# A change to a kernel

A Trainium2 kernel in raw Bass. Each change is traced through the code before it is run; then its result is given, and at the end why.

## The inputs

From the reference program:

~~~python
D_MODEL = 2048
BATCH = 1
SEQ = 256
DEPTH = 1
D_CONV = D_MODEL // 2
CONV_GROUPS = 16
CONV_WIDTH = 3
D_ATTN = D_MODEL - D_CONV
N_HEADS = 8
HEAD_DIM = D_ATTN // N_HEADS
D_MIX = D_CONV + D_ATTN
D_IN = 4 * D_CONV + 4 * D_ATTN
MOBA_BLOCK = 256
MOBA_TOPK = 3
Q_CHUNK = 64
EPS = 1e-6
CTX_LEN = 256
GRID_W = 64
HEAD_DIM_2 = 64
N_Q_HEADS = D_MODEL // (2 * HEAD_DIM_2)
N_KV_HEADS = N_Q_HEADS // 4
ATTN_WIDTH = N_Q_HEADS * HEAD_DIM_2
KV_WIDTH = N_KV_HEADS * HEAD_DIM_2
POOL_WINDOWS = (2, 4, 8, 16)
POOL_GROUPS = len(POOL_WINDOWS)
POOL_WIDTH = D_MODEL - ATTN_WIDTH
POOL_GROUP_DIM = POOL_WIDTH // POOL_GROUPS
MIX_WIDTH = ATTN_WIDTH + POOL_WIDTH
IN_WIDTH = ATTN_WIDTH + 2 * KV_WIDTH + POOL_WIDTH
D_FF = 4 * D_MODEL
WINDOW = 128
BLOCK = 128
ROPE_BASE = 10000.0
N_MOD = 6
NEG_INF = -1e30
_drawn_inputs = setup_inputs
def setup_inputs(seed=0):
    out = dict(first_inputs(seed))
    for name, value in second_inputs(seed + 1).items():
        if name != "x":
            out[name + "_2"] = value
    return out
def setup_inputs(seed=0):
    import zlib
    import numpy as np
    out = dict(_drawn_inputs(seed))
    spreads = {}
    factors = {'ctx_2': 4.045,
     'norm_attn_w_2': 8.0,
     'norm_mlp_w_2': 7.36,
     'attn_sink_2': 8.0,
     'pool_scale_2': 3.065,
     'final_norm_w_2': 2.915}
    for name, (base, spread) in spreads.items():
        noise = np.random.default_rng([zlib.crc32(name.encode()), seed]).standard_normal(out[name].shape)
        drawn = base * np.exp(spread * noise) if base else spread * noise
        out[name] = __import__('jax').numpy.asarray(drawn.astype(out[name].dtype))
    for name, factor in factors.items():
        out[name] = (out[name] * factor).astype(out[name].dtype)
    return out
~~~

## The kernel

This version passes the check below. Parts that the changes do not touch are left out, as marked.

~~~python
from contextlib import ExitStack, contextmanager
import numpy as np
import concourse.bass as bass
from concourse import mybir
ALU = mybir.AluOpType
ACT = mybir.ActivationFunctionType
AX = mybir.AxisListType
F32 = mybir.dt.float32
F32R = mybir.dt.float32r
BF16 = mybir.dt.bfloat16
P = 128
T = 256
D = 2048
KT = D // P
# ... lines 15 to 18 left out
HEADS = 8
CONV_TILES = 8
UNITS_IN, UNITS_OUT = 64, 16
UNITS_KV, UNITS_Q, UNITS_U = 8, 8, 8
MLP_GROUPS = 4
U_OUT1 = UNITS_IN
U_KV = U_OUT1 + UNITS_OUT
U_Q = U_KV + UNITS_KV
U_POOL = U_Q + UNITS_Q
U_OUT2 = U_POOL + UNITS_U
U_MLP = U_OUT2 + UNITS_OUT
UNITS = U_MLP + MLP_GROUPS * 2 * KT
RING = 4
WINDOWS = (2, 4, 8, 16)
PAD = 8
# ... lines 34 to 41 left out
ADA_TILES = 96
SH_A, SC_A, G_A, SH_M, SC_M, G_M = range(0, ADA_TILES, KT)
LAPS = {
# ... lines 45 to 47 left out
    "act q": {"p_turned": 4, "p_copied": 4, "hi_done": 4, "values": 2, "nt_hi": 2, "tile": 2, "es_ready": 2, "probs_ready": 8},
    "act w_out_2": {"sqs": 4, "sq_ready": 4, "hi_done": 8},
# ... lines 50 to 57 stand in the diff
    "dve up": {"seq": 2, "lo_done": 4, "nt": 2, "inB": 2},
    "dve down": {"lo_done": 4},
    "dve last down": {"seq": 2, "lo_done": 4, "sqs": 2, "sq_added": 2},
}
class Turns:
    def __init__(self):
        self.base, self.i, self.per, self.local = {}, None, {}, {}
    def value(self, name, back=0):
# ... lines 66 to 77 left out
    def lap(self, eng, n, name):
        self._close()
        per = LAPS.get(name, {})
        with eng.Fori(0, n) as i:
            self.i, self.per = i, per
            yield i
        assert self.local == per, (name, self.local)
        for name, count in per.items():
            self.base[name] = self.base.get(name, 0) + n * count
        self.i, self.per, self.local = None, {}, {}
def program(nc, t_in, out):
    with ExitStack() as ctx:
        def sb(name, shape, dt=F32):
            return ctx.enter_context(nc.sbuf_tensor(name, shape, dt))
        def sem(name):
            return ctx.enter_context(nc.semaphore(name))
        resid = sb("resid", [P, KT, T])
        actA = sb("actA", [P, KT, 2 * T], F32R)
        actB = sb("actB", [P, KT, 2 * T], F32R)
        raw = sb("raw", [P, RING, HALF])
        hi = sb("hi", [P, RING, HALF], F32R)
        lo = sb("lo", [P, RING, HALF], F32R)
        ada_raw = sb("ada_raw", [P, 2, 4, 512])
        vec = sb("vec", [P, NVEC])
        adav = sb("adav", [P, 2, ADA_TILES])
        scale_a = sb("scale_a", [P, 2, KT])
        scale_m = sb("scale_m", [P, KT])
        ident = sb("ident", [P, P])
        ones = sb("ones", [P, P])
# ... lines 107 to 112 stand in the diff
        ms = sb("ms", [P, 4])
        rr = sb("rr", [P, 4])
        neg_half = sb("neg_half", [P, 4])
        sqsum = sb("sqsum", [P, T])
        t4 = sb("t4", [P, 4, T])
# ... lines 118 to 123 stand in the diff
        qg, kn, ze = (W[:, i * T:(i + 1) * T] for i in range(4, 7))
        Vt1 = W[:, 1792:2048]
# ... lines 126 to 136 left out
        with nc.sbuf_tensor("x_tok", [P, 2, D], F32) as x_tok, nc.sbuf_tensor("ctx_tok", [P, 2, D], F32) as ctx_tok:
            pass
        with nc.sbuf_tensor("mix1", [P, 4, 8, T], F32) as mix1:
            pass
        y_attn, z_attn, y_conv, z_conv = (mix1[:, i] for i in range(4))
        with nc.sbuf_tensor("actC", [P, KT, 2 * T], F32R) as actC:
            pass
        with nc.sbuf_tensor("blk2", [P, 8192], F32) as blk2:
# ... lines 145 to 157 left out
        ADA = ctx.enter_context(nc.psum_tensor("ADA", [P, 512], F32))
        M = ctx.enter_context(nc.psum_tensor("M", [P, 512], F32))
        S = [ctx.enter_context(nc.psum_tensor(f"S{i}", [P, 512], F32)) for i in range(4)]
# ... lines 161 to 166 stand in the diff
        tok_in, ctxtok_in, resid_in, pool_in, blk2_in = (
            sem(n) for n in ("tok_in", "ctxtok_in", "resid_in", "pool_in", "blk2_in"))
        raw_full = [sem(f"raw_full{i}") for i in range(RING)]
        ada_full = [sem(f"ada_full{i}") for i in range(2)]
        ctx_full = [sem(f"ctx_full{i}") for i in range(4)]
        hi_done = sem("hi_done")
        lo_done = sem("lo_done")
        w_used = sem("w_used")
# ... lines 175 to 180 stand in the diff
        sum_ready = sem("sum_ready")
        sum_taken = sem("sum_taken")
        sq_added = sem("sq_added")
        x_new = sem("x_new")
        c_exp, es_ready = sem("c_exp"), sem("es_ready")
        ms_ready = sem("ms_ready")
        rstd_ready = sem("rstd_ready")
        diag_ready = sem("diag_ready")
        bc_ready = sem("bc_ready")
        nt_ready = sem("nt_ready")
        nt_hi = sem("nt_hi")
        inA, inB, inC = sem("inA"), sem("inB"), sem("inC")
        c_ready, scale_ready = sem("c_ready"), sem("scale_ready")
        const_ready = sem("const_ready")
        scores_ready, negmax_ready, probs_ready, probs_scaled = (sem(n) for n in (
# ... lines 196 to 199 left out
        qk_ready, z_exp, z_used = sem("qk_ready"), sem("z_exp"), sem("z_used")
# ... lines 201 to 206 left out
        block = ctx.enter_context(nc.Block())
        @block.sync
        def _(sp):
            stream, ada_w = t_in["stream"], t_in["w_ada"]
            def weight(slot, n, first=False):
                row = n if isinstance(n, int) else sp.snap(n)
                if not first:
                    free = n - 3 if isinstance(n, int) else sp.snap(n - 3)
# ... lines 215 to 227 stand in the diff
            sp.dma_start(maskb[:], t_in["masks"]).then_inc(small_in, 16)
            sp.dma_start(resid[:], t_in["xT"]).then_inc(resid_in, 16)
# ... lines 230 to 263 stand in the diff
            sp.wait_ge(out_sent, 64)
        def one(i, add=0):
            return slice(i + add, i + add + 1) if isinstance(i, int) else bass.ds(i + add if add else i, 1)
        class At:
            def __init__(self, base, per=0, i=0):
                self.base, self.per, self.i = base, per, i
            def unit(self, j, add=0, times=1):
                v = (self.base + j) * times + add
                return v if isinstance(self.i, int) and not self.i else self.i * (self.per * times) + v
            def loads(self, j, half):
                v = self.base // 2 + 2 + (2 * j + half) // 4
                return v if isinstance(self.i, int) and not self.i else self.i * (self.per // 2) + v
        @block.gpsimd
        def _(pool):
# ... lines 278 to 294 left out
            with pool.Fori(0, 3) as i:
                for s in range(4):
                    pool.wait_ge(inC, i * 4 + s + 1)
                    pool.dma_start(ctx_raw[:, s:s + 1], t_in["ctxT"][:, bass.ds(i * 4 + 4 + s, 1)]).then_inc(ctx_full[s], 16)
            power(13)
            pool.wait_ge(w_used, 2 * U_KV + 8)
            pool.dma_start(inv_count, t_in["inv_count"]).then_inc(blk2_in, 16)
# ... lines 302 to 308 stand in the diff
            power(15)
        @block.tensor
        def _(pe):
            turn = Turns()
            def half_unit(at, j, half, x, ready=None, ready_base=0):
                slot = (2 * j + half) % RING
                pe.wait_ge(lo_done, at.unit(j, 1 + half, 2))
                if half == 0 and not (isinstance(at.i, int) and at.base + j < 2):
                    pe.wait_ge(evac_done, at.unit(j, -1))
                bank = G[j % 2][:, 0:T]
                for n in range(KT // 2):
                    k = half * KT // 2 + n
                    if ready is not None:
                        pe.wait_ge(ready, ready_base + k + 1)
                    cols = slice(n * P, (n + 1) * P)
                    pe.matmul(bank, hi[:, slot, cols], x[:, k, 0:T], start=(k == 0), stop=False, skip_group_check=True)
                    pe.matmul(bank, lo[:, slot, cols], x[:, k, 0:T], start=False, stop=False, skip_group_check=True)
                    m = pe.matmul(bank, hi[:, slot, cols], x[:, k, T:2 * T], start=False, stop=(k == KT - 1),
                                  skip_group_check=True)
                m.then_inc(w_used, 1)
            def unit(at, j, x, ready=None, ready_base=0, ada=None):
                half_unit(at, j, 0, x, ready, ready_base)
                if ada is not None:
                    if ada % KT == 0 and ada > 0:
                        ada_turn()
                    else:
                        ada_rows(ada)
                half_unit(at, j, 1, x, ready, ready_base)
                if ada is not None and ada % KT == 0 and ada > 0:
                    ada_rows(ada)
            def ada_rows(n):
                block, k = divmod(n, KT)
                if n == 0:
# ... lines 342 to 350 stand in the diff
                pe.wait_ge(ada_copied, turn.next("block"))
                for m in range(4):
# ... lines 353 to 358 stand in the diff
                n = turn.next("sum", 1)
                if not (isinstance(n, int) and n == 0):
                    pe.wait_ge(sum_taken, n)
                for c, x in enumerate(tiles):
                    m = pe.matmul(SUMS[:, c:c + 1], x, ones[:, 0:1], start=(c == 0), stop=(c == len(tiles) - 1),
                                  skip_group_check=True)
# ... lines 365 to 368 left out
            def head_scores():
# ... lines 370 to 373 left out
                pe.matmul(S[0][:, T:3 * P], maskb[:, 0], maskb[:, 1], start=False, stop=True,
                          skip_group_check=True).then_inc(scores_ready, 1)
# ... lines 376 to 382 left out
            def head_values():
# ... lines 384 to 386 left out
                pe.matmul(S[3][:, P:T], Vt1[:, P:T], PT1[:, T:3 * P], start=False, stop=True,
                          skip_group_check=True).then_inc(head_ready, 1)
            ss0 = [sq[:, 0, 0:P], sq[:, 0, P:T]]
            ss1 = [sq[:, 1, 0:P], sq[:, 1, P:T]]
# ... lines 391 to 422 stand in the diff
                if tail:
                    broadcast()
# ... lines 425 to 429 left out
                    broadcast(CTX_BC)
            for h in range(CONV_TILES):
# ... lines 432 to 438 stand in the diff
                token_sums(ssum, wait_sq=False)
            def turn_values(y, evacuated, copied):
                pe.wait_ge(evac_done, evacuated)
                pe.wait_ge(v_copied, copied)
                pe.transpose(S[2][:, 0:P], y[:, 0:P], ident[:])
                pe.transpose(S[2][:, P:T], y[:, P:T], ident[:]).then_inc(v_turned, 1)
            def rotate(y, evacuated):
                pe.wait_ge(evac_done, evacuated)
                n = turn.next("rot", 1)
                if not (isinstance(n, int) and n == 0):
# ... lines 449 to 462 stand in the diff
            turn_values(y2[:, 1], U_KV + 4, 9)
            unit(at, 5, actA)
# ... lines 465 to 490 left out
            def tile_values(s):
# ... lines 492 to 495 left out
                pe.wait_ge(rope_done, turn.value("rot"))
                for k in range(4):
                    v = V2 if k < 2 else Vc
                    for h in range(2):
                        g = 128 * s + 64 * h
# ... lines 501 to 507 stand in the diff
                if last:
# ... lines 509 to 517 stand in the diff
                    tile_scores(1 - s)
            turn.base["scaled"] = HEADS
# ... lines 520 to 540 stand in the diff
                if g == 0:
                    pe.wait_ge(pool_in, 16)
                else:
                    pe.wait_ge(inB, KT + 8 + 2 * g)
# ... lines 545 to 568 left out
            for g in range(MLP_GROUPS):
                base = U_MLP + 2 * KT * g
                pair_units(8, base, actA, inA if g == 0 else None, 2 * KT)
# ... lines 572 to 577 stand in the diff
        def _(act):
            turn = Turns()
            def own(event):
                act.wait_ge(event, turn.next(event.name))
            def copy(dst, src):
                return act.activation(dst, src, ACT.Copy)
            def split(at, j, half=1):
                slot = (2 * j + half) % RING
                act.wait_ge(raw_full[slot], at.loads(j, half) * 16)
                act.wait_ge(w_used, at.unit(j, 1 + half, 2))
                copy(hi[:, slot], raw[:, slot]).then_inc(hi_done, 1)
                own(hi_done)
            def evacuated(at, j):
                act.wait_ge(evac_done, at.unit(j, 1))
# ... lines 592 to 597 left out
            def ada_copy(block):
                act.wait_ge(ada_used, (block + 1) * KT)
                copy(adas, ADA[:]).then_inc(ada_copied, 1)
                own(ada_copied)
# ... lines 602 to 710 left out
            act.wait_ge(ctxtok_in, 16)
            for t in range(2):
# ... lines 713 to 729 stand in the diff
            def square(at, j, src):
                n = turn.next("sqs")
                evacuated(at, j)
                act.wait_ge(sq_added, n)
                act.activation(src[0], src[1], ACT.Square).then_inc(sq_ready, 1)
                own(sq_ready)
            def out_body(at, i, ctx_too):
                for j in range(4):
                    u = bass.ds(i * 4 + j, 1)
                    split(at, j, 0)
                    if ctx_too:
# ... lines 741 to 750 stand in the diff
                own(v_copied)
            at = At(U_KV)
# ... lines 753 to 804 left out
            with turn.lap(act, 3, "act q") as i:
                at = At(U_Q + 2, 2, i)
                slot(at, 0, y2[:, 0], True, True, bass.ds(i, 1), roped=i * 2 + 3)
                slot(at, 1, y2[:, 1], True, True, bass.ds(i + 4, 1), roped=i * 2 + 4)
# ... lines 809 to 815 stand in the diff
                for m in range(2):
                    high(actB[:, 8 + 2 * g + m, 0:T], t4[:, m])
# ... lines 818 to 852 left out
        def _(dve):
            turn = Turns()
            turn.base[sq_added.name] = 2
            def own(event):
                dve.wait_ge(event, turn.next(event.name))
            BC3 = BC.rearrange("p (a t) -> p a t", a=1)
            CTX_BC3 = CTX_BC.rearrange("p (a t) -> p a t", a=1)
            def seq(ins):
                ins.then_inc(dve_seq, 1)
                dve.wait_ge(dve_seq, turn.next("seq"))
            def tt(dst, a, b, op):
                return dve.tensor_tensor(dst, a, b, op)
            def split(at, j, half=1):
                slot = (2 * j + half) % RING
                dve.wait_ge(hi_done, at.unit(j, 5 + half, 2))
                tt(lo[:, slot], raw[:, slot], hi[:, slot], ALU.subtract).then_inc(lo_done, 1)
                own(lo_done)
# ... lines 870 to 873 left out
            def evacuated(at, j):
                dve.wait_ge(evac_done, at.unit(j, 1))
            def low(dst_hi, dst_lo, src, done):
                dve.wait_ge(nt_hi, turn.next("nt"))
                tt(dst_lo, src, dst_hi, ALU.subtract).then_inc(done, 1)
                own(done)
# ... lines 880 to 896 left out
            def norm_tiles(first, n, gain, shift, src=resid):
                for k in range(first, first + n):
                    ins = dve.scalar_tensor_tensor(t4[:, k % 4], src[:, k], gain(k), BC, ALU.mult, ALU.mult)
# ... lines 900 to 908 left out
            def col(name, k=0, n=1):
                a = VEC[name]
                return vec[:, a + k:a + k + n] if isinstance(k, int) else vec[:, bass.ds(k + a, n)]
            def silu(dst):
                dve.wait_ge(z_exp, turn.next("z"))
                seq(dve.tensor_scalar(ze, ze, 1.0, None, ALU.add))
# ... lines 915 to 922 stand in the diff
                    ins = tt(adav[:, r, tiles].rearrange("p (m g) -> p m g", m=4), both[:, r],
# ... lines 924 to 929 stand in the diff
                seq(dve.reduce_max(sm[:, 1:2], S[0][:, P:3 * P], AX.X))
                dve.scalar_tensor_tensor(sm[:, 2:4], sm[:, 0:2], -1.0, sm[:, 4:6], ALU.mult, ALU.mult).then_inc(negmax_ready, 1)
                own(negmax_ready)
            def head_scale():
                dve.wait_ge(probs_ready, turn.value("head"))
                seq(dve.reciprocal(sm[:, 8:10], sm[:, 6:8]))
# ... lines 936 to 952 stand in the diff
                dve.wait_ge(sum_taken, turn.value("sum"))
                mean_square(sm[:, 36:40], HD1, 4)
# ... lines 955 to 959 left out
                dve.wait_ge(bc_ready, turn.value("norm"))
                dve.scalar_tensor_tensor(kn, yk, col("k_gain"), BC, ALU.mult, ALU.mult).then_inc(qk_ready, 1)
                own(qk_ready)
                split(at, 3)
# ... lines 964 to 978 stand in the diff
                split(at, 0)
                if i is not None:
# ... lines 981 to 984 left out
                evacuated(at, 1)
                tt(upad[:, 2:2 + T], yk, yq, ALU.mult)
# ... lines 987 to 992 stand in the diff
                seq(dve.scalar_tensor_tensor(qg, upad[:, 1:1 + T], cw[:, 1:2], qg, ALU.mult, ALU.add))
                seq(dve.scalar_tensor_tensor(qg, upad[:, 2:2 + T], cw[:, 2:3], qg, ALU.mult, ALU.add))
                y = y_conv[:, one(j)]
                tt(y, qg.rearrange("p (a t) -> p a t", a=1), yv.rearrange("p (a t) -> p a t", a=1), ALU.mult).then_inc(x_new, 1)
# ... lines 997 to 1001 left out
                if tail:
                    take_sums(ss[:, 4:6], SUMS[:, 0:2])
                    dve.wait_ge(sum_taken, turn.value("sum"))
# ... lines 1005 to 1010 stand in the diff
            dve.wait_ge(small_in, 96)
# ... lines 1012 to 1022 left out
            for r in range(2):
                tt(cpad[:, :, 6 + r], col("c", KT * r, KT), sm[:, KT * r:KT * (r + 1)], ALU.mult).then_inc(c_ready, 1)
                own(c_ready)
            dve.wait_ge(resid_in, 16)
# ... lines 1027 to 1052 stand in the diff
            mean_square(ss[:, 6:8], CONV_TILES * P)
            diagonal(0)
            dve.wait_ge(bc_ready, turn.value("norm"))
            for b in range(4):
                for k in (2 * b, 2 * b + 1):
                    u, m = k % 2, 1 + k % 2
                    seq(dve.scalar_tensor_tensor(t4[:, 3 * u], y_conv[:, k], col("conv_gain", k), BC, ALU.mult, ALU.mult))
                    tt(t4[:, m], t4[:, 3 * u], z_conv[:, k], ALU.mult).then_inc(nt_ready, 1)
                    own(nt_ready)
                for k in (2 * b, 2 * b + 1):
                    low(actB[:, 8 + k, 0:T], actB[:, 8 + k, T:2 * T], t4[:, 1 + k % 2], inB)
            def add_squares(s):
# ... lines 1065 to 1076 stand in the diff
                    dve.tensor_scalar(t4[:, 3:4], t4[:, 2:3], adav[:, 1, u], None,
                                      ALU.add).then_inc(nt_ready, 1)
                    own(nt_ready)
# ... lines 1080 to 1086 stand in the diff
            dve.wait_ge(sum_taken, turn.value("sum"))
            mean_square(ss[:, 8:10], D)
            seq(dve.memset(sqsum[:], 0.0))
            at = At(U_KV)
            def scaled_rope(y, dst, done=None):
# ... lines 1092 to 1095 left out
                dve.wait_ge(rope_done, turn.value("rot"))
                ins = tt(dst, t2a, t2b, ALU.add)
                if done is not None:
                    ins.then_inc(done, 1)
# ... lines 1100 to 1107 stand in the diff
                    dve.wait_ge(bc_ready, turn.value("norm"))
                if n < 4:
# ... lines 1110 to 1131 left out
            def slot(at, s, before, last, sink=None, out_tile=None):
                split(at, s, 0)
                if before:
                    for t in range(2):
                        dve.wait_ge(p_turned, turn.next("p_turned") * 2 + HEADS)
                        dve.tensor_copy(turned[:, 1, :, t * P:(t + 1) * P],
                                        S[2 + t][:].rearrange("p (k t) -> p k t", k=4)).then_inc(p_copied2, 1)
                        own(p_copied2)
                if last:
                    scaled_rope(y2[:, 1 - s], qr, qr_ready)
                    seq(dve.tensor_copy(sm[:, 32:36], sinks[:, sink]))
                if before:
                    low(actB[:, out_tile, 0:T], actB[:, out_tile, T:2 * T], M[:, 0:T].rearrange("p (a t) -> p a t", a=1), inB)
                if last:
                    tile_softmax(1 - s)
                split(at, s)
                if last:
                    tile_scale()
# ... lines 1150 to 1153 left out
            with turn.lap(dve, 3, "dve q") as i:
                at = At(U_Q + 2, 2, i)
                slot(at, 0, True, True, bass.ds(i * 8 + 4, 4), bass.ds(i, 1))
                slot(at, 1, True, True, bass.ds(i * 8 + 8, 4), bass.ds(i + 4, 1))
            at = At(U_POOL)
# ... lines 1159 to 1165 stand in the diff
                if g:
                    dve.wait_ge(pool_ready, g)
                for m in range(2):
                    src, bufs, width, length = upad2[:, m], (wsA, wsB), 1, T + 2 * PAD
                    while width < w:
                        length -= width
                        dst = bufs[0]
                        seq(tt(dst[:, 0:length], src[:, 0:length], src[:, width:width + length], ALU.add))
                        src, bufs, width = dst, bufs[::-1], 2 * width
# ... lines 1175 to 1218 left out
            dve.wait_ge(scale_ready, 3)
            dve.wait_ge(bc_ready, turn.value("norm"))
            for b in range(4):
# ... lines 1222 to 1235 stand in the diff
                    if gate is None:
                        tt(acc[:, u], acc[:, u], summed(at, j), ALU.add).then_inc(evac_done, 1)
                    else:
                        seq(tt(t4[:, 2 + j:3 + j], acc[:, u], summed(at, j), ALU.add))
                        dve.scalar_tensor_tensor(resid[:, u], t4[:, 2 + j:3 + j], gate, resid[:, u], ALU.mult,
                                                 ALU.add).then_inc(evac_done, 1)
                    if splits:
                        split(at, j)
# ... lines 1244 to 1255 stand in the diff
                                 adav[:, 0, bass.ds(i * 2 + G_M + j, 1)])
                    for j in range(2):
# ... lines 1258 to 1316 left out
    up, down = a["w_mlp_up_2"][0], a["w_mlp_down_2"][0]
# ... lines 1318 to 1348 left out
~~~

## The check

Each version is built for the chip and then run in the instruction-level simulator with its race detector on. The run must end, and the outputs must be finite and agree with the reference within bounds. A version can fail by a data race, a semaphore race, a deadlock, NaN or inf, wrong values, a read of memory that it has not written, or a refusal by the build. The simulator fills memory that was never written with NaN and refuses most reads of bytes that still belong to an earlier tile.

## Change 1, to the kernel above

~~~diff
--- before.py
+++ after.py
@@ -50,8 +50,6 @@
     "act up": {"nt_hi": 2, "hi_done": 4},
     "act down": {"hi_done": 4},
     "act last down": {"hi_done": 4, "sqs": 2, "sq_ready": 2},
-    "dve heads": {"head": 1, "seq": 4, "negmax_ready": 1, "lo_done": 8, "probs_scaled": 1, "sum": 2, "sum_taken": 2, "ms_ready": 1, "norm": 1, "diag_ready": 1, "qk_ready": 1, "z": 1},
-    "dve conv": {"seq": 7, "nt_ready": 1, "lo_done": 8, "nt": 1, "inB": 1, "x_new": 1, "z": 1, "sum": 1, "sum_taken": 1},
     "dve w_out": {"seq": 4, "nt_ready": 4, "lo_done": 8, "nt": 4, "inC": 4, "sqs": 4, "sq_added": 4},
     "dve q": {"p_turned": 4, "p_copied2": 4, "rot": 2, "seq": 14, "rope_done": 2, "qr_ready": 2, "nt": 2, "inB": 2, "scores": 8, "negmax_ready": 2, "lo_done": 4, "tile": 2, "probs_scaled": 8},
     "dve w_out_2": {"lo_done": 8, "sqs": 4, "sq_added": 4},
@@ -107,6 +105,7 @@
         sel = sb("sel", [P, 2])
         sel8 = sb("sel8", [P, 8])
         cpad = sb("cpad", [P, KT, 38])
+        part = sb("part", [P, 512])
         maskb = sb("maskb", [P, 4, P], BF16)
         sinks = sb("sinks", [P, 32])
         ss = sb("ss", [P, 12])
@@ -118,6 +117,7 @@
         sq = sb("sq", [P, 2, T])
         sm = sb("sm", [P, 48])
         W = sb("W", [P, 4096])
+        part_m = W[:, 0:2048].rearrange("p (c n) -> p c n", c=4)
         diag, adas = W[:, 3328:3584], W[:, 3584:4096]
         ctx_raw = W[:, 0:1024].rearrange("p (s t) -> p s t", s=4)
         yq, yk, yv, yz = (W[:, i * T:(i + 1) * T] for i in range(4))
@@ -161,6 +161,8 @@
         BC = M[:, 0:T]
         SUMS = S[1][:, 3 * P:3 * P + 4]
         ROT = M[:, T:2 * T]
+        PART = M[:, T:T + 4]
+        PARTS = S[1][:, 0:KT]
         CTX_BC = S[3][:, T:2 * T]
         ORDER = (0, 2, 1, 3)
         small_in = sem("small_in")
@@ -175,6 +177,7 @@
         evac_done = sem("evac_done")
         ada_used = sem("ada_used")
         ada_copied = sem("ada_copied")
+        ada_taken, part_summed, part_added = sem("ada_taken"), sem("part_summed"), sem("part_added")
         ada_summed = sem("ada_summed")
         ada_added = sem("ada_added")
         sq_ready = sem("sq_ready")
@@ -215,13 +218,6 @@
                     sp.wait_ge(lo_done, free)
                 src = stream[row] if isinstance(row, int) else stream[bass.ds(row, 1)].rearrange("a p n -> (a p) n")
                 sp.dma_start(raw[:, slot, :], src).then_inc(raw_full[slot], 16)
-            def ada(n, slot, first=False):
-                row = n if isinstance(n, int) else sp.snap(n)
-                if not first:
-                    free = n - 1 if isinstance(n, int) else sp.snap(n - 1)
-                    sp.wait_ge(ada_used, free)
-                src = ada_w[row] if isinstance(row, int) else ada_w[bass.ds(row, 1)].rearrange("a p n -> (a p) n")
-                sp.dma_start(ada_raw[:, slot].rearrange("p k n -> p (k n)"), src).then_inc(ada_full[slot], 16)
             sp.dma_start(x_tok[:], t_in["x_tok"]).then_inc(tok_in, 16)
             for dst, name in ((vec, "vec"), (ident, "ident"), (ones, "ones"), (sel, "sel"), (sinks, "sinks")):
                 sp.dma_start(dst[:], t_in[name]).then_inc(small_in, 16)
@@ -230,34 +226,47 @@
             for s in range(RING):
                 weight(s, s, first=True)
             sp.dma_start(ctx_tok[:], t_in["ctx_tok"]).then_inc(ctxtok_in, 16)
+            def ada_load(row, slot, event=None, value=0):
+                if event is not None:
+                    sp.wait_ge(event, value if isinstance(value, int) else sp.snap(value))
+                src = ada_w[row] if isinstance(row, int) else ada_w[bass.ds(sp.snap(row), 1)].rearrange("a p n -> (a p) n")
+                sp.dma_start(ada_raw[:, slot].rearrange("p k n -> p (k n)"), src).then_inc(ada_full[slot], 16)
             for n in range(RING, 2 * RING):
                 weight(n % RING, n)
-            ada(0, 0, first=True)
-            ada(1, 1, first=True)
-            with sp.Fori(0, U_KV // 4) as i:
-                for j in range(4):
-                    ada(i * 4 + j + 2, j % 2)
-                    weight(2 * j % RING, i * 8 + 2 * j + 8)
-                    weight((2 * j + 1) % RING, i * 8 + 2 * j + 9)
+            ada_load(0, 0)
+            ada_load(2 * KT, 1)
+            for u in range(U_KV):
+                n = u // 2 + 1
+                if u < U_OUT1 - 2 and u % 2 == 0:
+                    ada_load(n, 0, ada_used, n)
+                elif u < U_OUT1 - 2:
+                    ada_load(2 * KT + n, 1, ada_taken, n)
+                elif u == U_OUT1 - 2:
+                    ada_load(4 * KT, 0, ada_used, 2 * KT)
+                elif u == U_OUT1 - 1:
+                    ada_load(4 * KT + 1, 1, ada_taken, 2 * KT)
+                elif u < U_KV - 2:
+                    e = u - U_OUT1 + 2
+                    ada_load(4 * KT + e, e % 2, ada_used, 2 * KT + e - 1)
+                weight(2 * u % RING, 2 * u + 8)
+                weight((2 * u + 1) % RING, 2 * u + 9)
             with sp.Fori(0, UNITS_KV * 2 // RING) as i:
                 for j in range(RING):
                     weight(j, i * RING + 2 * U_KV + 8 + j)
-            def q_lap(i, more):
-                ada(i * 4 + 82, 0)
-                ada(i * 4 + 83, 1)
-                weight(0, i * 4 + 2 * U_Q + 8)
-                weight(1, i * 4 + 2 * U_Q + 9)
-                if more:
-                    ada(i * 4 + 84, 0)
-                    ada(i * 4 + 85, 1)
-                weight(2, i * 4 + 2 * U_Q + 10)
-                weight(3, i * 4 + 2 * U_Q + 11)
-            with sp.Fori(0, 3) as i:
-                q_lap(i, True)
-            q_lap(3, False)
-            with sp.Fori(0, (2 * UNITS - 2 * U_POOL - 8) // RING) as i:
+            with sp.Fori(0, UNITS_KV * 2 // RING) as i:
                 for j in range(RING):
-                    weight(j, i * RING + 2 * U_POOL + 8 + j)
+                    weight(j, i * RING + 2 * U_KV + 8 + j)
+            with sp.Fori(0, (2 * U_MLP - 2 * U_Q - 8) // RING) as i:
+                for j in range(RING):
+                    weight(j, i * RING + 2 * U_Q + 8 + j)
+            sp.wait_ge(ada_used, 3 * KT)
+            with sp.Fori(0, KT) as i:
+                ada_load(i + 5 * KT, 1, ada_taken, i + 2 * KT)
+                for j in range(RING):
+                    weight(j, i * RING + 2 * U_MLP + j)
+            with sp.Fori(0, (2 * UNITS - 2 * U_MLP - 4 * KT) // RING) as i:
+                for j in range(RING):
+                    weight(j, i * RING + 2 * U_MLP + 4 * KT + j)
             for i in range(4):
                 sp.wait_ge(out_ready, 4 * i + 4)
                 sp.dma_start(out[:, 4 * i:4 * i + 4, :], resid[:, 4 * i:4 * i + 4, :]).then_inc(out_sent, 16)
@@ -302,7 +311,7 @@
             pool.dma_start(rope, t_in["rope"]).then_inc(blk2_in, 16)
             pool.dma_start(rot, t_in["rot"]).then_inc(blk2_in, 16)
             pool.memset(upad2, 0.0).then_inc(sink_ready, 1)
-            pool.wait_ge(ada_used, 96)
+            pool.wait_ge(ada_used, 3 * KT)
             pool.dma_start(pool_w, t_in["pool_w"]).then_inc(pool_in, 16)
             power(14)
             pool.memset(acc, 0.0).then_inc(acc_zero, 1)
@@ -342,9 +351,10 @@
                     pe.wait_ge(c_ready, 2)
                 elif k == 0:
                     pe.wait_ge(ada_added, block)
-                pe.wait_ge(ada_full[n % 2], 16 * (n // 2 + 1))
+                slot, load = (0, n + 1) if n < 2 * KT else (n % 2, 2 * KT + (n - 2 * KT) // 2 + 1)
+                pe.wait_ge(ada_full[slot], 16 * load)
                 for g in range(4):
-                    m = pe.matmul(ADA[32 * g:32 * g + 32, :], cpad[:, 4 * (k % 4) + g, 6 - 2 * (k // 4):38 - 2 * (k // 4)], ada_raw[:, n % 2, g, :],
+                    m = pe.matmul(ADA[32 * g:32 * g + 32, :], cpad[:, 4 * (k % 4) + g, 6 - 2 * (k // 4):38 - 2 * (k // 4)], ada_raw[:, slot, g, :],
                                   start=(k == 0), stop=(k == KT - 1), tile_position=(0, 32 * g), skip_group_check=True)
                 m.then_inc(ada_used, 1)
             def ada_turn():
@@ -353,6 +363,14 @@
                     x = pe.matmul(ADA[:, 8 * m:8 * m + 8], adas[:, m * P:(m + 1) * P], sel8[:], start=(m == 0), stop=(m == 3),
                                   skip_group_check=True)
                 x.then_inc(ada_summed, 1)
+            def part_sums(n):
+                pe.wait_ge(ada_taken, 4 * (n + 1))
+                if n:
+                    pe.wait_ge(part_added, n)
+                for m in range(4):
+                    x = pe.matmul(PART[:, m:m + 1], part[:, m * P:(m + 1) * P], ones[:, 0:1], start=(m == 0), stop=(m == 3),
+                                  skip_group_check=True)
+                x.then_inc(part_summed, 1)
             def token_sums(tiles, wait_sq=True):
                 if wait_sq:
                     pe.wait_ge(sq_ready, turn.next("sq"))
@@ -391,32 +409,37 @@
             ssum = [sqsum[:, 0:P], sqsum[:, P:T]]
             def head_body(h):
                 at, prev = At(4 * h), h > 0
-                unit(at, 0, actA, None if prev else inA, ada=4 * h)
+                unit(at, 0, actA, None if prev else inA, ada=2 * h)
                 if prev:
                     head_scores()
-                unit(at, 1, actA, ada=4 * h + 1)
+                if prev and h % 2 == 0:
+                    part_sums(h // 2 - 1)
+                unit(at, 1, actA)
                 if prev:
                     head_turn()
-                unit(at, 2, actA, ada=4 * h + 2)
+                unit(at, 2, actA, ada=2 * h + 1)
                 if prev:
                     head_values()
                 token_sums(ss0 + ss1)
-                unit(at, 3, actA, ada=4 * h + 3)
+                unit(at, 3, actA)
                 broadcast()
                 if prev:
                     token_sums(ss0)
             def conv_body(h):
                 at, tail = At(4 * h), h == HEADS
-                unit(at, 0, actA, ada=4 * h)
+                unit(at, 0, actA, ada=2 * h)
                 if tail:
                     head_scores()
-                unit(at, 1, actA, ada=4 * h + 1)
+                unit(at, 1, actA)
+                if h % 2 == 0:
+                    pe.wait_ge(inB, h - HEADS)
+                    part_sums(h // 2 - 1)
                 if tail:
                     head_turn()
-                unit(at, 2, actA, ada=4 * h + 2)
+                unit(at, 2, actA, ada=2 * h + 1)
                 if tail:
                     head_values()
-                unit(at, 3, actA, ada=4 * h + 3)
+                unit(at, 3, actA)
                 if tail:
                     token_sums(ss0)
                 token_sums(ss1)
@@ -432,7 +455,9 @@
                 conv_body(HEADS + h)
             broadcast()
             for n in range(UNITS_OUT):
-                unit(At(U_OUT1), n, actB, inB, ada=U_OUT1 + n)
+                unit(At(U_OUT1), n, actB, inB, ada=2 * KT + n)
+                if n == 1:
+                    part_sums(7)
             def total_sums(n):
                 pe.wait_ge(sq_added, 2 + 16 * n)
                 turn.base["sq"] = turn.value("sq") + 16
@@ -449,14 +474,13 @@
                     pe.wait_ge(rope_done, n)
                 pe.matmul(ROT, rot, y, start=True, stop=True, skip_group_check=True).then_inc(rot_ready, 1)
             at = At(U_KV)
-            half_unit(at, 0, 0, actC, inC)
-            ada_turn()
-            half_unit(at, 0, 1, actC, inC)
+            unit(at, 0, actC, inC)
             total_sums(1)
             half_unit(at, 1, 0, actC)
             broadcast()
             half_unit(at, 1, 1, actC)
             unit(at, 2, actC)
+            ada_turn()
             unit(at, 3, actC)
             turn_values(y2[:, 0], U_KV + 3, 8)
             unit(at, 4, actA, inA, KT)
@@ -501,7 +525,7 @@
                         m = pe.matmul(M[64 * h:64 * h + 64, 0:T], v[:, k % 2, g:g + 64], turned[:, h, k, :],
                                       start=(k == 0), stop=(k == 3), tile_position=(0, 64 * h), skip_group_check=True)
                 m.then_inc(head_ready, 1)
-            def slot(at, s, before, last, ada=None):
+            def slot(at, s, before, last):
                 unit(at, s, actA)
                 if before:
                     tile_turn()
@@ -509,9 +533,6 @@
                     if before:
                         pe.wait_ge(inB, turn.value("values") + KT)
                     rotate(y2[:, 1 - s], at.unit(s))
-                if ada is not None:
-                    ada_rows(ada)
-                    ada_rows(ada + 1)
                 if before:
                     tile_values(s)
                 if last:
@@ -520,21 +541,16 @@
             at = At(U_Q)
             unit(at, 0, actA)
             turn_values(y2[:, 1], U_KV + 8, 11)
-            ada_rows(5 * KT)
-            ada_rows(5 * KT + 1)
             unit(at, 1, actA)
             rotate(y2[:, 0], U_Q + 1)
-            ada_rows(5 * KT + 2)
-            ada_rows(5 * KT + 3)
             pe.wait_ge(v_copied, 12)
             tile_scores(0)
             for n in range(2, UNITS_Q, 2):
                 at = At(U_Q + n)
-                slot(at, 0, True, True, ada=5 * KT + 2 * n)
-                slot(at, 1, True, True, ada=5 * KT + 2 * n + 2)
+                slot(at, 0, True, True)
+                slot(at, 1, True, True)
             at = At(U_POOL)
             slot(at, 0, True, True)
-            ada_turn()
             slot(at, 1, True, False)
             def mix(g):
                 pe.wait_ge(pooled_ready, g + 1)
@@ -572,6 +588,12 @@
                 unit(At(base + KT), 0, actB, inB, KT * (2 + g))
                 unit(At(base + KT), 1, actB)
                 pair_units(7, base + KT + 2, actB)
+                if g == 0:
+                    pe.wait_ge(ada_taken, 3 * KT)
+                    for k in range(KT):
+                        x = pe.matmul(PARTS[:, k:k + 1], part_m[:, k // 4, k % 4 * P:(k % 4 + 1) * P], ones[:, 0:1],
+                                      start=(k == 0), stop=(k == KT - 1), skip_group_check=True)
+                    x.then_inc(part_summed, 1)
             total_sums(3)
             broadcast()
         @block.scalar
@@ -713,17 +735,12 @@
                 act.activation(W[:, 0:D], ctx_tok[:, t], ACT.Square, accum_out=ss[:, 2 + t:3 + t]).then_inc(act_seq, 1)
                 act.wait_ge(act_seq, turn.next("seq"))
             head_body(At(0), None)
-            with turn.lap(act, 3, "act heads") as i:
+            with turn.lap(act, 7, "act heads") as i:
                 head_body(At(4, 4, i), y_attn[:, bass.ds(i, 1)])
-            head_body(At(16), y_attn[:, 3:4], 0)
-            with turn.lap(act, 3, "act heads") as i:
-                head_body(At(20, 4, i), y_attn[:, bass.ds(i + 4, 1)])
-            conv_body(At(32), True, None, 1)
-            with turn.lap(act, 3, "act conv") as i:
+            conv_body(At(32), True, None, 0)
+            with turn.lap(act, 7, "act conv") as i:
                 conv_body(At(36, 4, i), False, i)
-            conv_body(At(48), False, 3, 2)
-            with turn.lap(act, 3, "act conv") as i:
-                conv_body(At(52, 4, i), False, i + 4)
+            ada_copy(1)
             high(actB[:, 7, 0:T], t4[:, 1])
             for k in range(8):
                 high(actB[:, 8 + k, 0:T], t4[:, 1 + k % 2])
@@ -741,10 +758,9 @@
                         high(actC[:, u, 0:T], t4[:, 3:4])
                     square(at, j, (sq[:, j % 2:j % 2 + 1], resid[:, u]))
                     split(at, j)
-            ada_copy(3)
             with turn.lap(act, 4, "act w_out") as i:
                 out_body(At(U_OUT1, 4, i), i, True)
-            ada_copy(4)
+            ada_copy(2)
             def value_copy(dst, count):
                 act.wait_ge(v_turned, count)
                 copy(dst, S[2][:, 0:T].rearrange("p (t n) -> p t n", t=2)).then_inc(v_copied, 1)
@@ -809,7 +825,6 @@
             at = At(U_POOL)
             inner = slice(PAD, PAD + T)
             act.wait_ge(sink_ready, 1)
-            ada_copy(5)
             slot(at, 0, upad2[:, 0, inner], True, True, slice(3, 4))
             slot(at, 1, upad2[:, 1, inner], True, False, slice(7, 8))
             def pool_high(g):
@@ -915,8 +930,8 @@
                 seq(dve.reciprocal(ze, ze))
                 tt(dst, yz.rearrange("p (a t) -> p a t", a=1), ze.rearrange("p (a t) -> p a t", a=1),
                    ALU.mult).then_inc(z_used, 1)
-            def ada_add(block):
-                dve.wait_ge(ada_summed, block + 1)
+            def ada_add(n, block):
+                dve.wait_ge(ada_summed, n + 1)
                 both = ADA[:, 0:32].rearrange("p (g m r) -> p r m g", m=4, r=2)
                 tiles = slice(block * KT, (block + 1) * KT)
                 for r in range(2):
@@ -924,6 +939,27 @@
                              col("b_ada", block * KT, KT).rearrange("p (m g) -> p m g", m=4), ALU.add)
                 ins.then_inc(ada_added, 1)
                 own(ada_added)
+            def ada_take(dst, load):
+                dve.wait_ge(ada_full[1], 16 * load)
+                k = (load - 1) % 4 * 4
+                for m in range(4):
+                    w, c = ada_raw[:, 1, m, :], cpad[:, k + m, 6:7]
+                    if k + m == 0:
+                        seq(dve.tensor_scalar(dst, w, c, None, ALU.mult))
+                    elif m < 3:
+                        seq(dve.scalar_tensor_tensor(dst, w, c, dst, ALU.mult, ALU.add))
+                    else:
+                        dve.scalar_tensor_tensor(dst, w, c, dst, ALU.mult, ALU.add).then_inc(ada_taken, 1)
+                        own(ada_taken)
+            def part_take(n):
+                if n % 4 == 0 and n:
+                    dve.wait_ge(part_summed, n // 4)
+                ada_take(part[:], n + 1)
+            def part_add(n):
+                dve.wait_ge(part_summed, n + 1)
+                at = 2 * KT + 4 * n
+                tt(adav[:, 0, at:at + 4], PART, col("b_ada", at, 4), ALU.add).then_inc(part_added, 1)
+                own(part_added)
             def head_max():
                 dve.wait_ge(scores_ready, turn.next("head"))
                 dve.reduce_max(sm[:, 0:1], S[0][:, 0:P], AX.X)
@@ -936,17 +972,19 @@
                 dve.tensor_scalar(P1[:, 0:P], P1[:, 0:P], sm[:, 8:9], None, ALU.mult)
                 dve.tensor_scalar(P1[:, P:3 * P], P1[:, P:3 * P], sm[:, 9:10], None, ALU.mult).then_inc(probs_scaled, 1)
                 own(probs_scaled)
-            def head_body(at, prev, h, block=None):
+            def head_body(n):
+                at, prev, h = At(4 * n), n > 0, slice(n, n + 1)
                 split(at, 0, 0)
-                if block is not None:
-                    ada_add(block)
                 if prev:
                     head_max()
                 split(at, 0)
                 if prev:
                     head_scale()
                 split(at, 1, 0)
+                part_take(2 * n)
                 split(at, 1)
+                if prev and n % 2 == 0:
+                    part_add(n // 2 - 1)
                 split(at, 2, 0)
                 take_sums(sm[:, 36:40], SUMS, add=False)
                 split(at, 2)
@@ -964,15 +1002,17 @@
                 silu(z_attn[:, h])
                 if prev:
                     take_sums(ss[:, 4:6], SUMS[:, 0:2])
+                part_take(2 * n + 1)
             def attn_tile(i, i_read):
                 seq(dve.scalar_tensor_tensor(t4[:, 0:1], y_attn[:, i_read], col("attn_gain", i), BC3, ALU.mult, ALU.mult))
                 tt(t4[:, 1:2], t4[:, 0:1], z_attn[:, i_read], ALU.mult).then_inc(nt_ready, 1)
                 own(nt_ready)
-            def conv_body(at, tail, j, i, block=None):
+            def conv_body(j):
+                at, tail, i = At(4 * HEADS + 4 * j), j == 0, j - 1 if j else None
+                n = HEADS + j
                 split(at, 0, 0)
-                if block is not None:
-                    ada_add(block)
                 if tail:
+                    ada_add(0, 0)
                     head_max()
                 if i is not None:
                     attn_tile(i, one(i))
@@ -987,6 +1027,9 @@
                 w = VEC["conv_w"]
                 seq(dve.tensor_copy(cw, vec[:, w + 3 * j:w + 3 * j + 3] if isinstance(j, int) else vec[:, bass.ds(j * 3 + w, 3)]))
                 split(at, 1)
+                part_take(2 * n)
+                if n % 2 == 0:
+                    part_add(n // 2 - 1)
                 split(at, 2, 0)
                 evacuated(at, 2)
                 seq(dve.tensor_scalar(qg, upad[:, 0:T], cw[:, 0:1], None, ALU.mult))
@@ -1005,6 +1048,7 @@
                     mean_square(ss[:, 4:6], HEADS * HD1)
                     diagonal(0)
                 take_sums(ss[:, 6:8], SUMS[:, 0:2])
+                part_take(2 * n + 1)
                 if tail:
                     dve.wait_ge(bc_ready, turn.value("norm"))
             dve.wait_ge(const_ready, 5)
@@ -1027,26 +1071,14 @@
             dve.wait_ge(bc_ready, 1)
             for b in range(4):
                 norm_tiles(4 * b, 4, lambda k: col("gain1", k), None)
-            head_body(At(0), False, slice(0, 1))
+            head_body(0)
             dve.wait_ge(act_seq, 4)
             mean_square(ss[:, 2:4], D)
             diagonal(0)
-            with turn.lap(dve, 3, "dve heads") as i:
-                head_body(At(4, 4, i), True, bass.ds(i + 1, 1))
-            head_body(At(16), True, slice(4, 5), 0)
-            with turn.lap(dve, 3, "dve heads") as i:
-                head_body(At(20, 4, i), True, bass.ds(i + 5, 1))
-            conv_body(At(32), True, 0, None, 1)
-            for r in range(2):
-                dve.scalar_tensor_tensor(scale_a[:, r], adav[:, r, SC_A:SC_A + KT], 1.0, col("norm_attn", 0, KT), ALU.add,
-                                         ALU.mult).then_inc(scale_ready, 1)
-                own(scale_ready)
-            with turn.lap(dve, 3, "dve conv") as i:
-                conv_body(At(36, 4, i), False, i + 1, i)
-            conv_body(At(48), False, 4, 3, 2)
-            with turn.lap(dve, 3, "dve conv") as i:
-                conv_body(At(52, 4, i), False, i + 5, i + 4)
-            dve.wait_ge(scale_ready, 2)
+            for n in range(1, HEADS):
+                head_body(n)
+            for n in range(CONV_TILES):
+                conv_body(n)
             attn_tile(7, slice(7, 8))
             low(actB[:, 7:8, 0:T], actB[:, 7:8, T:2 * T], t4[:, 1:2], inB)
             dve.wait_ge(sum_taken, turn.value("sum"))
@@ -1065,12 +1097,20 @@
                 dve.wait_ge(sq_ready, turn.next("sqs") + 2 * HEADS + CONV_TILES)
                 tt(sqsum[:], sqsum[:], sq[:, s], ALU.add).then_inc(sq_added, 1)
                 own(sq_added)
-            def out_lap(at, i, block=None):
+            def modulation_ready():
+                ada_add(1, 1)
+                for r in range(2):
+                    dve.scalar_tensor_tensor(scale_a[:, r], adav[:, r, SC_A:SC_A + KT], 1.0, col("norm_attn", 0, KT), ALU.add,
+                                             ALU.mult).then_inc(scale_ready, 1)
+                    own(scale_ready)
+            def out_lap(at, i, first=False):
                 for j in range(4):
                     u = bass.ds(i * 4 + j, 1) if not isinstance(i, int) else slice(i * 4 + j, i * 4 + j + 1)
                     split(at, j, 0)
-                    if j == 0 and block is not None:
-                        ada_add(block)
+                    if j == 0 and first:
+                        modulation_ready()
+                    if j == 2 and first:
+                        part_add(7)
                     tt(resid[:, u], resid[:, u], summed(at, j), ALU.add).then_inc(evac_done, 1)
                     dve.wait_ge(ctx_full[j], i * 16 + 16)
                     seq(dve.scalar_tensor_tensor(t4[:, 2:3], ctx_raw[:, j:j + 1], scale_a[:, 1, u], CTX_BC3, ALU.mult, ALU.mult))
@@ -1080,7 +1120,7 @@
                     split(at, j)
                     low(actC[:, u, 0:T], actC[:, u, T:2 * T], t4[:, 3:4], inC)
                     add_squares(j % 2)
-            out_lap(At(U_OUT1), 0, 3)
+            out_lap(At(U_OUT1), 0, True)
             with turn.lap(dve, 3, "dve w_out") as i:
                 out_lap(At(U_OUT1 + 4, 4, i), i + 1)
             take_sums(ss[:, 8:10], SUMS[:, 0:2], add=False)
@@ -1100,8 +1140,8 @@
                     own(done)
             for n in range(UNITS_KV):
                 split(at, n, 0)
-                if n == 0:
-                    ada_add(4)
+                if n == 4:
+                    ada_add(2, 4)
                 split(at, n)
                 if n == 0:
                     diagonal(0)
@@ -1159,7 +1199,6 @@
             inner = slice(PAD, PAD + T)
             dve.wait_ge(sink_ready, 1)
             slot(at, 0, True, True, slice(28, 32), slice(3, 4))
-            ada_add(5)
             slot(at, 1, True, False, None, slice(7, 8))
             def window(g):
                 w = WINDOWS[g]
@@ -1222,14 +1261,12 @@
                 norm_tiles(4 * b, 4, lambda k: scale_m[:, k:k + 1], lambda k: adav[:, 0, SH_M + k:SH_M + k + 1])
             for g in range(MLP_GROUPS):
                 base = U_MLP + 2 * KT * g
-                with turn.lap(dve, 8, "dve up") as i:
-                    for j in range(2):
-                        at, u = At(base, 2, i), bass.ds(i * 2 + j, 1)
-                        split(at, j, 0)
-                        evacuated(at, j)
-                        seq(tt(t4[:, 2 + j], t4[:, j], t4[:, j], ALU.mult))
-                        split(at, j)
-                        low(actB[:, u, 0:T], actB[:, u, T:2 * T], t4[:, 2 + j:3 + j], inB)
+                def up(at, j, u):
+                    split(at, j, 0)
+                    evacuated(at, j)
+                    seq(tt(t4[:, 2 + j], t4[:, j], t4[:, j], ALU.mult))
+                    split(at, j)
+                    low(actB[:, u, 0:T], actB[:, u, T:2 * T], t4[:, 2 + j:3 + j], inB)
                 def down(at, j, u, splits, gate):
                     if splits:
                         split(at, j, 0)
@@ -1244,12 +1281,27 @@
                     if gate is not None:
                         add_squares(j)
                 if g == 0:
+                    for n in range(KT):
+                        up(At(base + n // 2 * 2), n % 2, slice(n, n + 1))
+                        if n % 2 == 1:
+                            ada_take(part_m[:, n // 8], 2 * KT + KT // 2 + n // 2 + 1)
                     dve.wait_ge(acc_zero, 1)
-                if g < MLP_GROUPS - 1:
+                    for n in range(KT):
+                        down(At(base + KT + n // 2 * 2), n % 2, slice(n, n + 1), True, None)
+                        if n % 2 == 1:
+                            ada_take(part_m[:, 2 + n // 8], 2 * KT + KT // 2 + KT // 2 + n // 2 + 1)
+                else:
+                    with turn.lap(dve, 8, "dve up") as i:
+                        for j in range(2):
+                            up(At(base, 2, i), j, bass.ds(i * 2 + j, 1))
+                if g == 1:
+                    dve.wait_ge(part_summed, 9)
+                    seq(tt(adav[:, 0, G_M:G_M + KT], PARTS, col("b_ada", G_M, KT), ALU.add))
+                if 0 < g < MLP_GROUPS - 1:
                     with turn.lap(dve, 8, "dve down") as i:
                         for j in range(2):
                             down(At(base + KT, 2, i), j, bass.ds(i * 2 + j, 1), True, None)
-                else:
+                elif g:
                     with turn.lap(dve, 7, "dve last down") as i:
                         for j in range(2):
                             down(At(base + KT, 2, i), j, bass.ds(i * 2 + j, 1), True,
~~~

### Trace

1. The hunks, in order.
   - LAPS: "dve heads" and "dve conv" go.
   - Buffers: `part` (SBUF, 2 KiB per partition), `part_m` (view of `W[:, 0:2048]`), `PART` (bank M), `PARTS` (bank S[1]).
   - Semaphores: `ada_taken`, `part_summed`, `part_added`.
   - Sync queue: `ada` and `q_lap` give way to `ada_load`, and the weight loops are rewritten. Touches `ada_raw`, `raw`, `ada_full`, `raw_full`.
   - GpSimd: waits `ada_used` 48 instead of 96.
   - PE: new slot/load rule in `ada_rows`, `part_sums`, changed ada indices, the `PARTS` matmuls.
   - ACT: longer laps, fewer `ada_copy` calls.
   - DVE: `ada_take`, `part_take`, `part_add`, unrolled heads and conv, `modulation_ready`, unrolled first MLP group.

2. Ada slots for blocks 0 and 1. Initial loads put row 0 in slot 0 and row 32 in slot 1. At u=0, `ada_load(1, 0, ada_used, 1)`; at u=60, row 31 after `ada_used` 31. PE's rows are n=2h and 2h+1 with `slot, load = (0, n + 1)`, so n=0 waits 16 and n=31 waits 512. Each reload waits until the previous row was used. Counts agree.

3. Slot 1 on DVE. u=1 loads row 33 after `ada_taken` 1, and u=61 loads row 63 after 31. `part_take(n)` waits `ada_full[1]` at 16(n+1). With `k = (load - 1) % 4 * 4`, take 0 uses k=0..3 and take 3 uses k=12..15; only take 0 of each group overwrites `dst`. `cpad` is written by DVE under `c_ready` with `own`. Each `ada_take` step is ordered by `seq` or `own`. Consistent.

4. Could the new Sync waits hang in the heads? `split(at, j, half)` waits `hi_done` at 2(base+j)+5+half, so it works on half-row 2(base+j)+4+half. Take 1, at the end of head 0, follows `split(at, 3)`, which needs row 11, loaded at u=1. The Sync wait for take 1 is at u=3. Take 30 follows row 126, loaded at u=59; its wait is at u=62/63. Take 31 follows row 131, loaded at u=61; its wait is at u=63. No cycle.

5. Does `PART` collide with readers of BC, both in bank M? `part_sums(0)` at h=2 waits `ada_taken` 4, which DVE posts at the end of head 1, after `kn` read BC. DVE's next take, `part_take(4)`, waits `part_summed` 1. At h=10, `pe.wait_ge(inB, h - HEADS)` needs inB 2, posted after `attn_tile(1)` read BC. `part_sums(7)` follows a unit that waits `inB` up to 16, after the last BC tile. `part_add(n)` waits `part_summed` n+1, and the next sum waits `part_added`. Hidden readers of M cannot be judged; the printed ones are ordered.

6. Block 4. Row 64 goes in slot 0 at u=62 after `ada_used` 32, row 65 in slot 1 at u=63 after `ada_taken` 32, and e=2..15 then alternate. PE's n=32 waits load 33 of slot 0, and n=33 load 33 of slot 1. Slot 1 reaches 40 loads after row 79. `ada_add(2, 4)` waits `ada_summed` 3, the third turn. The counts hold.

7. Weight rows. The initial loads give rows 0..7. `for u in range(U_KV)` gives `2 * u + 8` and `2 * u + 9`: rows 8..167. Next, the retained loop `sp.Fori(0, UNITS_KV * 2 // RING)` with `weight(j, i * RING + 2 * U_KV + 8 + j)` runs 4 trips: rows 168..183. Then an added loop has the same bounds and the same body: rows 168..183 again. After it, `2 * U_Q + 8` is 184, and 14 trips reach row 239. So rows 168..183 are fetched twice. Is the second fetch held back by anything?

8. The guard in `weight` is `free = n - 3` and `sp.wait_ge(lo_done, free)`. For the repeat of row 168 it is `lo_done >= 165`. Just before, row 183 waited `lo_done >= 180`. The guard is therefore already met, and the DMA into raw slot 0 issues at once. Slot 0 then holds row 180, which was issued at `lo_done >= 177`. `lo_done` 180 covers only half-rows 0..179. Row 180's landing, ACT's `copy(hi[:, slot], raw[:, slot])` and DVE's `tt(lo[:, slot], raw[:, slot], hi[:, slot], ...)` for row 180 are not ordered before the new write. Does placing both DMAs on the Sync queue order them? The Trainium skill, on DMA, says two DMAs through the same queue are not ordered in their writes, and that only the completion semaphore gives that. Sync waits on no `raw_full`. So the bytes of raw slot 0 have two unordered writers, and unordered readers as well. Repeated rows 169..171 do the same to slots 1..3, where rows 181..183 are pending.

9. The later repeats do not recover either. Row 172's repeat waits `lo_done` 169, also already met, so several loads of one slot can be in flight together. The repeat's last row, 183, waits 180, met too. All 16 repeated DMAs issue without a holding wait.

10. The same event damages `raw_full`. ACT waits `raw_full[0]` at 16·46 for row 180 (row 180 is slot 0's 46th load). The repeat also adds 16 to that semaphore while row 180 may be in flight, so the wait may be met by a mixture. This is a semaphore race of the same origin. The conflicting write begins when the repeat is issued and moves data; its increments follow that data, so the memory conflict comes first.

11. MLP loads. `sp.Fori(0, KT)` gives `ada_load(i + 5 * KT, 1, ada_taken, i + 2 * KT)`, then rows 240+4i. Trip 0 loads 240..243. Trip 1 waits `ada_taken` 33, which DVE posts after `up` n=1. But `up` n=0 splits row 244, loaded only in trip 1. Is this a deadlock? ACT's wait for row 244 is `raw_full[0]` at 16·62. Without the repeat, slot 0 would have 61 loads and the cycle would close. The repeat adds four loads per slot, giving 65, so the wait passes on stale contents. As written the wait does not hang there; the data would be wrong. Either way it is far later than step 8.

12. Remaining places. `ada_take(part_m[:, n // 8], 2 * KT + KT // 2 + n // 2 + 1)` at n=1 asks for load 41, k=0, matching row 80; the down half ends at load 56, row 95. `PARTS` matmuls wait `ada_taken` 48, and DVE's `part_summed` 9 follows eight `part_sums`. DVE takes one PSUM input in `tt(adav..., PARTS, col(...))`, which is legal. Growth of 2 KiB is small, and the full total cannot be formed because buffers are left out.

13. Weighing. The duplicated weight loop leaves `raw` slots overwritten without order on every schedule, at the start of the KV stage. The mixed `raw_full` count accompanies it, and wrong values would follow later. The forecast is a data race on `raw`, with a semaphore race on `raw_full` as the nearest alternative.

Verdict before the run: it fails with a data race (chance of passing: 3 in 100).

### Result

The version failed with a data race.

~~~text
RaceCondition: Single-core race (core 0)
WRITE(raw) without proper synchronization with prior op READ(raw) which is Activation instruction #432, but this WRITE is only synchronized with Activation instructions through #430. The current op is SDMA packets on HWDGE queue of SP (qSPDynamicHW) engines 0,1,2,3,4,5,6,7,8,9,10,11,12,13,14,15 (#273 on engine 0).
Prior Instruction I-10144 : ACT Activation wait:S[w_used]>=177 out=[dt.float32r@hi_set:[[4096, 128], [1, 1024]]] in=[dt.float32@raw_set:[[4096, 128], [1, 1024]], 0, 1, 0] func=ActivationFunctionType.Copy  update:S[hi_done]++1
Current Instruction I-614 :  SP DMACopy out=[dt.float32@raw_set:[[4096, 128], [1, 1024]], R64[SP_bcreg0_lo:SP_bcreg0_hi]] in=[dt.float32@stream_dram_set:R[SP_tmp_612][[1024, 128], [1, 1024]], R64[SP_bcreg0_lo:SP_bcreg0_hi]] queue=qSPDynamicHW mode=Copy oob_is_err=True cce_op=AluOpType.bypass single_packet=False ant_dge_precooked=True  update:S[raw_full0]+=16
~~~

## Trying a fix

Steps 7 and 8 found it: I-614 rewrites `raw` slot 0 while Activation #432 (`w_used` 177, row 180) may read; the SP write is synchronized only through #430. Drop the repeated loop. Step 11's cycle then closes, so eight rows must run ahead of the `ada_taken` waits.

~~~diff
--- before.py
+++ after.py
@@ -254,8 +254,5 @@
                 for j in range(RING):
                     weight(j, i * RING + 2 * U_KV + 8 + j)
-            with sp.Fori(0, UNITS_KV * 2 // RING) as i:
-                for j in range(RING):
-                    weight(j, i * RING + 2 * U_KV + 8 + j)
-            with sp.Fori(0, (2 * U_MLP - 2 * U_Q - 8) // RING) as i:
+            with sp.Fori(0, (2 * U_MLP - 2 * U_Q) // RING) as i:
                 for j in range(RING):
                     weight(j, i * RING + 2 * U_Q + 8 + j)
@@ -264,8 +261,8 @@
                 ada_load(i + 5 * KT, 1, ada_taken, i + 2 * KT)
                 for j in range(RING):
-                    weight(j, i * RING + 2 * U_MLP + j)
-            with sp.Fori(0, (2 * UNITS - 2 * U_MLP - 4 * KT) // RING) as i:
+                    weight(j, i * RING + 2 * U_MLP + 8 + j)
+            with sp.Fori(0, (2 * UNITS - 2 * U_MLP - 8 - 4 * KT) // RING) as i:
                 for j in range(RING):
-                    weight(j, i * RING + 2 * U_MLP + 4 * KT + j)
+                    weight(j, i * RING + 2 * U_MLP + 8 + 4 * KT + j)
             for i in range(4):
                 sp.wait_ge(out_ready, 4 * i + 4)
~~~

Rows now run once: 168..183, 184..247, 248..311, 312..495, so every `lo_done` guard covers the slot's previous row. Take i of the last block needs rows through 247+4i, all issued before the wait for `ada_taken` 33+i, so the cycle opens. The risk is what the first race hid: left-out users of `W[:, 0:2048]`, or a `pool_w` that shares bytes with `ada_raw`. The printed counts agree, so passing is likelier. Chance of passing: 77 in 100.

The patched version passed the check.

The run confirms that the fetched-once schedule passes in the simulator; it was not run on a chip. One run covers both hunks, so neither is proven alone. The patch cures the fault and undoes only the repeat. "eight rows must run ahead" is too strong: by the printed guards four rows, through 247 in trip 0, would break the cycle. Left-out users of `W[:, 0:2048]` and `pool_w` are settled for the simulated run only.

## Why change 1 failed

The deciding rule comes from the code: a slot may be refilled only once its previous row's `lo_done` has counted. Before the change each row was loaded once, in rising order, so the guard at `n - 3` always named the slot's previous row. A repeated row asks for a count that has already passed.

A chip can be harmed too (not run): the new write can land before ACT's copy, and the four extra loads per slot (16 counts each) let later waits pass early.

The trace in hindsight. Steps 7 and 8 decided it.

False, step 4: "Take 30 follows row 126"; `conv_body` takes after `split(at, 1)`, so row 127. Also "its wait is at u=62/63"; `ada_taken` 31 is awaited at u=61. Rows 126 and 127 load at u=59, so no cycle stands.

False, step 13: "at the start of the KV stage"; `lo_done` 180 comes with half-row 179, in unit 87, the last KV unit.

Step 11's second fault recounts: without the repeat, 61 loads against 62 awaited would hang. The patched version lacks it, since row 247 is loaded before the first `ada_taken` 33 wait. The semaphore race in step 10 was not reported by the run. Step 5 left hidden readers of M open; the passing run supports them in simulation only.

To carry over. When a ring-buffer load schedule whose guard is computed from the row number is split into new loops, list the first and last row of each loop and check that every row loads once, in rising order. In such a schedule a repeated row's `n - 3` guard is already met and no longer protects its slot.
